# A change to a kernel

A Trainium2 kernel in raw Bass. Each change is traced through the code before it is run; then its result is given, and at the end why.

## The inputs

From the reference program:

~~~python
D_MODEL = 1024
BATCH = 1
SEQ = 256
DEPTH = 2
D_MIX = D_MODEL
GLA_HEADS = 4
GLA_DK = 64
GLA_DV = 128
GLA_QK = GLA_HEADS * GLA_DK
GLA_WIDTH = GLA_HEADS * GLA_DV
GLA_LOWRANK = 16
GLA_TAU = 16.0
GLA_CHUNK = 64
SSD_HEADS = 8
SSD_HEADDIM = 64
SSD_WIDTH = SSD_HEADS * SSD_HEADDIM
SSD_GROUPS = 2
SSD_STATE = 64
SSD_BC = SSD_GROUPS * SSD_STATE
SSD_CONV = 4
SSD_CONV_DIM = SSD_WIDTH + 2 * SSD_BC
SSD_CHUNK = 128
D_FF = 3584
N_EXPERTS = 8
TOP_K = 2
EPS = 1e-6
IN_SIZES = (GLA_QK, GLA_QK, GLA_WIDTH, GLA_WIDTH, GLA_LOWRANK,
            SSD_WIDTH, SSD_WIDTH, SSD_BC, SSD_BC, SSD_HEADS)
IN_SPLITS = [int(s) for s in np.cumsum(IN_SIZES)[:-1]]
D_IN_PROJ = int(sum(IN_SIZES))
DEPTH_2 = 1
GRID_W = 64
CTX_LEN = 256
N_MOD = 6
D_HY = 512
HY_ORDER = 2
HY_BANDS = 16
HY_EMB = 1 + 2 * HY_BANDS
HY_FFN = 64
HY_DECAY_TARGET = 1e-2
HY_FAST_PCT = 0.3
HY_SLOW_PCT = 1.5
NA_HEADS = 8
HEAD_DIM = 64
D_NA = NA_HEADS * HEAD_DIM
WIN_ROWS = 8
WIN_COLS = 16
ROPE_THETA = 10000.0
def setup_inputs(seed=0):
    out = dict(first_inputs(seed))
    for name, value in second_inputs(seed + 1).items():
        if name != "x":
            out[name + "_2"] = value
    return out
def setup_inputs(seed=0):
    import zlib
    import numpy as np
    out = dict(_drawn_inputs(seed))
    spreads = {}
    factors = {'gla_norm_w': 3.875,
     'conv_b': 3.036,
     'ssd_norm_w': 3.441,
     'norm1_g_2': 3.35,
     'b_in_2': 2.815,
     'hy_conv_b_2': 3.485,
     'hy_f1_b_2': 4.127,
     'hy_f2_b_2': 3.364,
     'hy_f3_b_2': 3.024,
     'hy_sin_freq_2': 6.095,
     'q_norm_g_2': 8.0,
     'k_norm_g_2': 22.097,
     'na_rpb_2': 64.0,
     'norm2_g_2': 8.0,
     'peer_u_2': 2.783}
    for name, (base, spread) in spreads.items():
        noise = np.random.default_rng([zlib.crc32(name.encode()), seed]).standard_normal(out[name].shape)
        drawn = base * np.exp(spread * noise) if base else spread * noise
        out[name] = jnp.asarray(drawn.astype(out[name].dtype))
    for name, factor in factors.items():
        out[name] = (out[name] * factor).astype(out[name].dtype)
    return out
~~~

## The kernel

This version passes the check below. Parts that the changes do not touch are left out, as marked.

~~~python
import math
from collections import deque
from contextlib import ExitStack
from itertools import chain
import numpy as np
import concourse.bass as bass
from concourse import mybir
ALU = mybir.AluOpType
ACT = mybir.ActivationFunctionType
AX = mybir.AxisListType
F32 = mybir.dt.float32
U32 = mybir.dt.uint32
# ... lines 13 to 15 left out
D = 1024
L = 256
EPS = 1e-6
SLOT = 4096
NSLOT = 5
ARENA = 22848
NHIGH = 6
BIG = -3.0e38
def layout(items):
    at, out = 0, {}
# ... lines 26 to 40 left out
HC, NHC = layout([("C", 512), ("S", 512), ("CI", 512), ("SI", 512), ("dec", 1024), ("ropeC", 256),
# ... lines 42 to 55 left out
        self.sems, self.at, self.counting = sems, {}, True
# ... lines 57 to 62 left out
    def mark(self, inst, name=None):
        inst.then_inc(self.sem, 1)
        self.n[self.name] += 1
        if name is not None:
            self.at[name] = self.now
        return inst
# ... lines 69 to 75 left out
        self.banks, self.emptied = banks, {}
        self.restart()
    def restart(self):
        self.n, self.held, self.bank, self.before = {}, {}, {}, {}
    def place(self, name, among=range(8)):
        n = self.n.get(among, 0)
        i, self.n[among] = among[n % len(among)], n + 1
        self.before[name], self.held[i], self.bank[name] = self.held.get(i), name, self.banks[i]
# ... lines 84 to 88 left out
        self.bufs, self.halves, self.sems = bufs, halves, sems
        self.emptied, self.loaded, self.buf, self.slot, self.half = {}, {}, {}, {}, {}
        self.restart()
    def restart(self):
        self.n, self.order, self.held, self.before = 0, list(range(len(self.bufs))), {}, {}
# ... lines 94 to 96 left out
        self.before[name] = list(dict.fromkeys(self.held[h] for h in halves if h in self.held))
# ... lines 98 to 115 left out
HALF = (4, 5, 6, 7)
# ... lines 117 to 131 left out
def program(nc, T):
    with ExitStack() as ctx:
        def sb(name, n, dt=F32):
            return ctx.enter_context(nc.sbuf_tensor(name, [128, n], dt))[:, :]
        def sem(name):
            return ctx.enter_context(nc.semaphore(name))
        P = Count({s: sem(f"pe_{s}") for s in STAGES})
        V = Count({s: sem(f"dve_{s}") for s in STAGES})
        A = Count({s: sem(f"act_{s}") for s in STAGES})
# ... lines 141 to 144 left out
        xT = sb("xT", 2048).rearrange("p (k t) -> p k t", k=8)
        mods = sb("mods", 4 * 48)
        small = sb("small", 32)
        accb = sb("accb", 1024)
        selb = sb("sel", 1024)
        with ExitStack() as stage:
            hflat = stage.enter_context(nc.sbuf_tensor("h", [128, 2048], F32))[:, :]
            slots = [stage.enter_context(nc.sbuf_tensor(f"ring{i}", [128, SLOT], F32))[:, :] for i in range(NSLOT)]
            arena = stage.enter_context(nc.sbuf_tensor("arena", [128, ARENA], F32))[:, :]
        hflat_r = sb("h_r", 2048, F32R)
        slots_r = [sb(f"ring_r{i}", SLOT, F32R) for i in range(NSLOT)]
        arena_r = sb("arena_r", ARENA, F32R)
        hT = hflat.rearrange("p (k t) -> p k t", k=8)
# ... lines 158 to 161 left out
        psum = ctx.enter_context(nc.psum_tensor("ps", [128, 4096], F32))[:, :]
        ps = Psum([psum[:, 512 * i:512 * i + 512] for i in range(8)])
        in_pv, in_x, in_cs, in_wide, in_sel, in_ms = [(sem(f"{n}_loaded"), 16) for n in
# ... lines 165 to 167 left out
        in_ctx, in_hc = (sem("ctx_loaded"), 16), (sem("hc_loaded"), 16)
        out_stored = (sem("out_stored"), 16)
        def pvc(name, i=0, n=1, rows=128):
            o = PV[name][0] + i
            return pv[0:rows, o:o + n]
# ... lines 173 to 180 left out
        def v4(x, k):
            return x.rearrange("p (k t) -> p k t", k=k)
        class Arena:
            def __init__(self, limit=ARENA):
                self.at, self.limit = 0, limit
            def __call__(self, n):
                a, self.at = self.at, self.at + n
                assert self.at <= self.limit, (self.at, self.limit)
                return arena[:, a:a + n]
        ident, ones, bones = cst("ident"), cst("ones"), cst("bones")
# ... lines 191 to 196 stand in the diff
                self.names = [self.name]
                self.bias, self.outs, self.waste = bias, outs, waste
# ... lines 199 to 244 left out
        def ffn_memory():
            buf, m = Arena(ARENA - 3336), Views()
            def both(n):
                o = buf.at
# ... lines 249 to 255 stand in the diff
            m.h = v4(buf(2048), 8)
            m.hh, m.hl = v4(hflat_r, 8), v4(arena_r[:, at:at + 2048], 8)
# ... lines 258 to 282 left out
        def second_memory():
# ... lines 284 to 304 left out
            m.filt, m.gate = filt, v4(filt, 16)
            m.kp = v4(zs[:, 4 * 258:4 * 258 + 2048], 8)
            m.kcp = v4(fb_, 8)
            m.yna, m.sq = v4(ctx_[:, 0:1024], 4), v4(ctx_[:, 1024:2048], 4)
            m.rr = v4(arena[:, ARENA - NHC:ARENA - NHC + 1024], 4)
            hct = arena[:, ARENA - NHC + 1024:ARENA - NHC + 2048]
            m.tmpb, m.st = hct[:, 0:256], hct[:, 256:264]
            kn_, kc_ = (x.rearrange("p k t -> p (k t)") for x in (m.kn, m.kc))
            m.sc = [kn_[:, 0:512], kn_[:, 512:1024]]
# ... lines 314 to 345 left out
        mx, fm, mo, se2, pr = mixer_memory(), ffn_memory(), moe_memory(), second_memory(), peer_memory()
# ... lines 347 to 372 left out
        def acc(m):
            return ps.banks[m // 2][:, 256 * (m % 2):256 * (m % 2) + 256]
        def half(b, j):
            return b[:, 256 * j:256 * j + 256]
        def sp(e):
            def load(name, src, rows=128):
                base, loaded = ring.place(name)
                for used in ring.free(name):
                    e.wait_ge(*used)
                e.dma_start(base[0:rows, 0:src.shape[1]], src).then_inc(loaded, 16)
# ... lines 383 to 389 left out
            e.dma_start(xT, T["xT"].rearrange("p (k t) -> p k t", k=8)).then_inc(in_x[0], 16)
# ... lines 391 to 426 left out
            e.wait_ge(*P["moe done"])
            e.wait_ge(*V["moe done"])
            e.wait_ge(*A["moe done"])
            n0 = list(ring.bytes)
            with e.If(e.value_load(mo.over, min_val=0, max_val=1)):
                experts(1)
# ... lines 433 to 445 stand in the diff
            load("bias", T["bias"])
            kept = ring.slot["bias"]
            ring.order, ring.n = [(kept + 1 + i) % NSLOT for i in range(NSLOT - 1)], 0
            hidden = list(behind["second"])
# ... lines 450 to 465 left out
            e.dma_start(T["out"].rearrange("(k p) t -> p k t", p=128), xT).then_inc(out_stored[0], 16)
            e.wait_ge(*out_stored)
        def pe(e):
            def bank(name, among=range(8)):
                b = ps.place(name, among)
                if ps.free(name):
                    e.wait_ge(*ps.free(name))
                return b
            def summed(out, pairs):
                for i, (a, b) in enumerate(pairs):
                    last = e.matmul(out, a, b, start=(i == 0), stop=(i == len(pairs) - 1))
                return last
# ... lines 478 to 484 left out
            def three(out, xs, ws, start, stop):
                e.matmul(out, xs[0], ws[0], start=start, stop=False, skip_group_check=True)
                e.matmul(out, xs[0], ws[1], start=False, stop=False, skip_group_check=True)
                return e.matmul(out, xs[1], ws[0], start=False, stop=stop, skip_group_check=True)
            def arrived(name):
                e.wait_ge(*ring.loaded[name])
            def done(name):
                ring.emptied[name] = P.now
            def proj(tile, c0, nch, rhs, name, among=range(8)):
                for m0 in range(0, nch, 2):
                    b = bank((*name, m0 // 2), among)
                    for j in range(2):
# ... lines 497 to 506 stand in the diff
            P.stage("ada")
            e.wait_ge(*in_cs)
            norm(("norm1", 0))
            def mixer(l):
                m = mx
                P.stage(f"mix{l}")
# ... lines 513 to 520 stand in the diff
                done(("w_in", l, "rest"))
                b = bank(("la", l))
                e.wait_ge(*in_wide)
                e.wait_ge(*V["alr", l])
# ... lines 525 to 637 left out
                for n in range(2):
                    arrived(("w_out", l, n))
                    tile = cols_of(("w_out", l, n))
                    for mm in range(4 * n, 4 * n + 4):
                        c = 128 * (mm - 4 * n)
# ... lines 643 to 651 stand in the diff
                    for mm in range(4 * n, 4 * n + 4):
                        c = 128 * (mm - 4 * n)
                        for k in range(4, 8):
# ... lines 655 to 661 stand in the diff
                    bank(("ff", i), (i,))
                def split(*unit):
                    e.wait_ge(*V["low", unit])
                    return fm.high[dense_at[unit] % NHIGH], ring_low[ring.half[unit]]
                def down(f):
                    e.wait_ge(*V["ff low", f, 3])
                    for h in range(2):
                        high, low = (v4(p, 2) for p in split("down", f, h))
                        for j in range(2):
                            acts = fm.acth[f % 2][:, 2 * h + j, :], fm.actl[f % 2][:, 2 * h + j, :]
# ... lines 672 to 679 stand in the diff
                    high, low = (v4(p, 8) for p in split(w, f, j // 2))
                    c = slice(128 * (j % 2), 128 * (j % 2) + 128)
                    for k in range(8):
                        if f == 0 and j == 0 and w == "gate":
                            e.wait_ge(*V["h low", k])
# ... lines 685 to 687 left out
                for f in range(7):
                    for j in range(4):
# ... lines 690 to 692 left out
                        if j % 2:
                            done(("gate", f, j // 2))
# ... lines 695 to 709 stand in the diff
                        b = bank(("htm", t, q))
                        P.mark(turned(b, [hT[:, 4 * q + k, 128 * t:128 * t + 128] for k in range(4)]),
# ... lines 712 to 717 left out
            def experts(turn):
# ... lines 719 to 731 left out
                def split(unit):
                    e.wait_ge(*V["low", unit])
                    return m.high[unit_at[unit] % NHIGH], ring_low[ring.half[unit]]
# ... lines 735 to 744 left out
                def down(i):
                    x, f = divmod(i, 7)
                    if f == 0:
                        for n in range(2):
                            bank(("my", turn, x, n), (3 + n,))
                    e.wait_ge(*V["act low", turn, i])
                    for h in range(2):
                        high, low = (v4(p, 2) for p in split(("md", turn, i, h)))
                        for j in range(2):
                            acts = m.ath[:, 2 * h + j, :], m.atl[:, 2 * h + j, :]
                            for n in range(2):
                                c = slice(512 * n, 512 * n + 512)
                                last = three(ps.banks[3 + n], acts, (high[:, j, c], low[:, j, c]),
                                             f == 0 and h == 0 and j == 0, f == 6 and h == 1 and j == 1)
                        P.mark(last, ("md", turn, i, h))
                        done(("md", turn, i, h))
# ... lines 761 to 770 left out
                for i in range(56):
                    x, f = divmod(i, 7)
                    if f == 0:
                        e.wait_ge(*V["xg low", turn, x])
# ... lines 775 to 787 left out
                down(55)
# ... lines 789 to 798 stand in the diff
            experts(0)
            P.at["moe done"] = P.now
            e.wait_ge(*V["moe done"])
            e.wait_ge(*A["moe done"])
# ... lines 803 to 815 left out
            def piece(c0, i, n, rhs, ready):
                def f():
                    if i == 0:
# ... lines 819 to 828 stand in the diff
                return f
            def piece_tm(i, rhs, ready):
                def f():
                    if i == 0:
# ... lines 833 to 839 stand in the diff
                    if i == 3:
# ... lines 841 to 848 left out
            for i, (wname, rows) in enumerate((("f1w", 33), ("f2w", 64), ("f3w", 64))):
# ... lines 850 to 852 left out
                src = hcc("feats", rows=33) if i == 0 else m.ha[0:64, :]
# ... lines 854 to 930 left out
            for i, (h, t) in enumerate(its):
                b = bank(("turn", i))
                e.wait_ge(*V["scaled", i])
# ... lines 934 to 964 left out
            def query(h, quarters=range(4)):
                tile = cols_of(("w_pq", h // 2))
# ... lines 967 to 976 stand in the diff
# ... lines 977 to 1001 left out
            for t in range(2):
                for q in range(2):
                    bank(("peer", t, q), (2 * t + q,))
                for n in range(32):
# ... lines 1006 to 1012 left out
                    for j in range(4):
                        rows = row_buffer(4 * g + j)[0]
                        for c in range(8):
                            last = e.matmul(ps.banks[2 * t + c // 4][:, 128 * (c % 4):128 * (c % 4) + 128],
                                            rows[:, 1024 + 128 * c:1152 + 128 * c], m.diag[g % 2][:, j, :],
                                            start=(n == 0 and j == 0 and c % 4 == 0), stop=(n == 31 and j == 3),
                                            skip_group_check=True)
# ... lines 1020 to 1022 left out
        def dve(e):
            def v(inst, name=None):
                V.mark(inst, name)
                e.wait_ge(*V.now)
            def emptied(name):
                ps.emptied[name] = V.now
# ... lines 1029 to 1051 stand in the diff
                    if name == ("norm2", 0) and k:
                        h_low(k - 1)
                if name == ("norm2", 0):
                    h_low(7)
            def h_low(k):
                e.wait_ge(*A["h high", k])
                v(e.scalar_tensor_tensor(fm.hl[:, k, :], fm.h[:, k, :], mod[0][:, 24 + k:25 + k],
                                         fm.hh[:, k, :].bitcast(F32), ALU.add, ALU.subtract), ("h low", k))
            def dense_low(*unit):
# ... lines 1061 to 1068 stand in the diff
                    tile = v4(ring.buf[name], n)
                    e.wait_ge(*ring.loaded[name])
                    e.wait_ge(*A[t.ready])
# ... lines 1072 to 1078 left out
            def some(pieces, n):
# ... lines 1080 to 1088 stand in the diff
                m = mx
                V.stage(f"mix{l}")
                hidden = chain.from_iterable(ada(t) for t in behind[f"mix{l}"])
                b = taken(("alr", l))
                v(e.tensor_copy(m.alr[0:16, :], b[0:16, 0:256]), ("alr", l))
# ... lines 1094 to 1194 left out
                for n in range(3):
# ... lines 1196 to 1198 left out
                    for h in range(4):
                        r = slice(64 * (h % 2), 64 * (h % 2) + 64)
                        at = 256 * (h // 2) + 128 * (h % 2)
                        src = b[r, at:at + 128]
# ... lines 1203 to 1219 left out
                for g in range(2):
                    r = slice(64 * g, 64 * g + 64)
# ... lines 1222 to 1232 stand in the diff
                for c in range(4):
                    b = taken(("y", l, c))
                    v(e.scalar_tensor_tensor(m.yT[:, c, :], m.xc[:, c, :], pvc(f"d_skip{l}", c), b[:, 0:256],
# ... lines 1236 to 1258 stand in the diff
                        dense_low("down", f - 1, 1)
                    if f > 1:
                        e.wait_ge(*P["down", f - 2])
                    for j in range(4):
# ... lines 1263 to 1267 left out
                        e.wait_ge(*A["ff high", f, j])
                        v(e.tensor_tensor(fm.actl[f % 2][:, j, :], fm.sil[:, j, :],
                                          fm.acth[f % 2][:, j, :].bitcast(F32), ALU.subtract), ("ff low", f, j))
                        if j % 2 and f < 6:
                            dense_low("gate", f + 1, j // 2)
                            dense_low("up", f + 1, j // 2)
# ... lines 1274 to 1285 stand in the diff
                v(e.tensor_copy(m.lg, taken("router")[:, 0:16]))
# ... lines 1287 to 1462 left out
                      ("conv in", 1) if o == 0 else "hyena done")
# ... lines 1464 to 1472 stand in the diff
                for p in range(2):
                    b = taken(("rope", x, p))
                    two, r2 = xx[:, 2 * p:2 * p + 2, :], m.rr[:, 2 * p:2 * p + 2, :]
                    v(e.tensor_tensor(r2, v4(b, 2), rope[1], ALU.mult))
                    emptied(("rope", x, p))
                    v(e.tensor_tensor(two, two, rope[0], ALU.mult))
                    v(e.tensor_tensor(two, two, r2, ALU.add))
            e.wait_ge(*G["kp zero"])
            for h in range(8):
                r = slice(64 * (h % 2), 64 * (h % 2) + 64)
                v(e.tensor_copy(m.kp[r, h, :], m.kn[r, h // 2, :]), "kp")
# ... lines 1484 to 1497 left out
            def scaled(i):
# ... lines 1499 to 1501 left out
                v(e.tensor_scalar(p_, p_, m.st[:, c3 + 2:c3 + 3], None, ALU.mult), ("scaled", i))
            e.wait_ge(*ring.loaded["bias"])
# ... lines 1504 to 1506 left out
            hidden = chain.from_iterable(ada(t) for t in behind["second"])
# ... lines 1508 to 1525 left out
            for n in range(2):
# ... lines 1527 to 1535 stand in the diff
            def top16(vals, out_v, out_i):
# ... lines 1537 to 1608 left out
        def act(e):
            def a(out, src, func, name=None, **kw):
                A.mark(e.activation(out, src, func, **kw), name)
                e.wait_ge(*A.now)
            def emptied(name):
                ps.emptied[name] = A.now
# ... lines 1615 to 1636 stand in the diff
                if n >= NHIGH:
                    e.wait_ge(*ring.emptied[dense[n - NHIGH]])
                a(fm.high[n % NHIGH], ring.buf[unit], ACT.Copy, ("high", unit))
# ... lines 1640 to 1642 left out
            A.stage("ada")
# ... lines 1644 to 1649 stand in the diff
                e.wait_ge(*V["dt", l])
# ... lines 1651 to 1695 left out
                for p in range(2):
# ... lines 1697 to 1712 stand in the diff
                        dense_high("down", f - 1, 1)
                    if f > 1:
                        e.wait_ge(*P["down", f - 2])
                    for j in range(4):
                        b = taken(("gu", f, j))
                        if f:
                            e.wait_ge(*V["ff low", f - 1, j])
# ... lines 1720 to 1725 left out
                    if f == 0:
                        e.wait_ge(*in_c2)
                        for cond in (cond1, cond2):
# ... lines 1729 to 1734 stand in the diff
                e.wait_ge(*in_c2_again)
# ... lines 1736 to 1743 left out
            def experts(turn):
# ... lines 1745 to 1751 left out
                def high(w, i, h):
# ... lines 1753 to 1755 left out
                    if n >= NHIGH:
                        e.wait_ge(*P[units[n - NHIGH]])
# ... lines 1758 to 1763 left out
                def down(x):
                    e.wait_ge(*P["md", turn, 7 * x + 6, 1])
                    if x:
                        e.wait_ge(*P["mout", turn, x - 1, 3])
                    for n in range(2):
                        a(m.ysb[:, 512 * n:512 * n + 512], ps.bank["my", turn, x, n], ACT.Copy, ("ysb", turn, x))
                        emptied(("my", turn, x, n))
# ... lines 1771 to 1795 left out
                high("md", 55, 0)
# ... lines 1797 to 1814 stand in the diff
            experts(0)
            A.at["moe done"] = A.now
            e.wait_ge(*P["moe done"])
            e.wait_ge(*V["moe done"])
            A.stage("moe2")
            with e.If(e.value_load(mo.over, min_val=0, max_val=1)):
                experts(1)
# ... lines 1822 to 1833 stand in the diff
            def biased(c0, i, dst, col):
# ... lines 1835 to 1847 left out
            pieces += [biased(1536, i, m.qn, 12) for i in range(2)]
# ... lines 1849 to 1856 stand in the diff
                fill()
# ... lines 1858 to 1870 left out
            pieces = [biased(3072 + 512 * n, i, m.gate[:, 4 * n:4 * n + 4, :], 24 + 4 * n)
                      for n in range(4) for i in range(2)]
# ... lines 1873 to 1879 stand in the diff
            for h in range(8):
# ... lines 1881 to 1907 left out
# ... lines 1908 to 1917 stand in the diff
# ... lines 1918 to 1924 left out
            def exp_gates(t, h):
                gate = m.gate[t][:, 16 * h:16 * h + 16]
# ... lines 1927 to 1951 left out
        def pool(e):
            def g(inst, name=None):
                G.mark(inst, name)
                e.wait_ge(*G.now)
# ... lines 1956 to 1962 stand in the diff
# ... lines 1963 to 1965 left out
            e.wait_ge(*V["first done"])
# ... lines 1967 to 2087 left out
    r, qc, i, kc = np.arange(4), np.arange(64), np.arange(4), np.arange(64)
    dr = (i[None, :] - r[:, None] + 7)[:, None, :, None]
    dcx = (np.clip(kc[None, :] - qc[:, None], -15, 15) + 15)[None, :, None, :]
    bias = x["na_rpb_2"][0][:, dr, dcx].reshape(8, 2, 128, 256).transpose(2, 1, 0, 3).reshape(128, 4096)
# ... lines 2092 to 2117 left out
        for name, at in (("qk", 0), ("v", 512), ("g", 1024), ("z", 1552), ("xs", 2064)):
# ... lines 2119 to 2121 left out
    ins, T = {}, {}
# ... lines 2123 to 2125 left out
        T[name] = nc.dram_tensor(f"in_{name}", a.shape, mybir.dt.from_np(a.dtype), kind="ExternalInput").ap()
# ... lines 2127 to 2130 left out
~~~

## The check

Each version is built for the chip and then run in the instruction-level simulator with its race detector on. The run must end, and the outputs must be finite and agree with the reference within bounds. A version can fail by a data race, a semaphore race, a deadlock, NaN or inf, wrong values, a read of memory that it has not written, or a refusal by the build. The simulator fills memory that was never written with NaN and refuses most reads of bytes that still belong to an earlier tile. The race detector takes semaphore waits and drains, with what follows from them, as order. Queue order serves between TensorE's matmuls and transposes, except in the row-tile case below; on another engine it does not order a compute instruction's write after an earlier compute instruction's read, whatever the distance. It also counts as data races, when nothing orders them, two engines on one PSUM bank and 32-partition quadrant, reads included; two matmuls from different row tiles of one tiling mode into one bank and quadrant; and two Pool instructions in which different Q7 cores both read or both write the same 16 partitions, the cores being counted from each operand's start partition. A wait on an engine's compute instruction covers its earlier compute instructions. Most reads of SBUF or PSUM bytes last written under another tensor's name are refused, padding included.

## Change 1, to the kernel above

~~~diff
--- before.py
+++ after.py
@@ -191,6 +191,7 @@
         m2 = mods[:, 96:192].rearrange("p (c m) -> p c m", c=2)
         mod = [mods[:, 0:48], mods[:, 48:96], m2[:, 0, :], m2[:, 1, :]]
         scr_end = arena[:, ARENA - 3336:ARENA - 1024]
+        eps, spare = small[:, 26:27], small[:, 27:28]
         class Ada:
             def __init__(self, name, w, n, s, ready, bias, outs, waste):
                 self.name, self.w, self.n, self.s, self.ready = (name, n), w[n], n, s, ready
@@ -249,7 +250,7 @@
                 buf(2 * n)
                 return arena_r[:, o:o + n], arena_r[:, o + n:o + 2 * n]
             buf(NHIGH * 2048)
-            m.high = [arena_r[:, 2048 * i:2048 * i + 2048] for i in range(NHIGH)]
+            m.high = [arena_r[:, 2048 * i:2048 * i + 2048] for i in (2, 3, 4, 5, 0, 1)]
             acts = [both(1024) for _ in range(2)]
             m.acth, m.actl = ([v4(x[i], 4) for x in acts] for i in range(2))
             at = buf.at
@@ -433,13 +434,13 @@
             with e.Else():
                 for s, (at, to) in enumerate(zip(n0, ring.bytes)):
                     e.sem_inc(ring.sems[s], to - at)
+            for n in range(2):
+                load(("w_in2", 512 * n), T["w_in2"][n])
             e.wait_ge(*P["norm done"])
             e.wait_ge(*V["first done"])
             e.wait_ge(*A["norm done"])
             e.dma_start(hc, T["hc"]).then_inc(in_hc[0], 16)
             e.dma_start(se2.ctxT, T["ctxT"].rearrange("(k p) t -> p k t", p=128)).then_inc(in_ctx[0], 16)
-            for n in range(2):
-                load(("w_in2", 512 * n), T["w_in2"][n])
             load("f4", T["f4w"], 64)
             for n in range(2, 8):
                 load(("w_in2", 512 * n), T["w_in2"][n])
@@ -497,10 +498,23 @@
                         c = c0 + 128 * (m0 + j)
                         last = summed(half(b, j), [(tile[:, k, c:c + 128], rhs[:, k, :]) for k in range(8)])
                     P.mark(last, (*name, m0 // 2))
-            def norm(name, n=8):
-                b = bank(name)
-                e.wait_ge(*A[name, "squares"])
-                P.mark(summed(b[:, 0:256], [(ones, sq_of[name][:, k, :]) for k in range(n)]), name)
+            def norm_sum(name, p, among=HALF):
+                if p == 0:
+                    bank(name, among)
+                e.wait_ge(*A[name, "squares", p])
+                for k in (2 * p, 2 * p + 1):
+                    last = e.matmul(ps.bank[name][:, 0:256], ones, sq_of[name][:, k, :], start=(k == 0),
+                                    stop=(k == 7), skip_group_check=True)
+                if p == 3:
+                    P.mark(last, name)
+            def norm(name):
+                for p in range(4):
+                    norm_sum(name, p, range(8))
+            def summed_as(out, pairs, name):
+                for i, (a, b) in enumerate(pairs):
+                    e.wait_ge(*A[name, i])
+                    last = e.matmul(out, a, b, start=(i == 0), stop=(i == len(pairs) - 1))
+                return last
             sq_of = {n: v4(s[:, 0:2048], 8) for n, s in (
                 (("norm1", 0), scr_end), (("norm1", 1), scr_end), (("norm2", 0), scr_end), (("norm2", 1), scr_end),
                 ("final", scr_end), ("norm_x", se2.scr), ("norm_ctx", se2.scr), ("norm_peer", pr.scr))}
@@ -513,8 +527,8 @@
                 arrived(("w_in", l, "rest"))
                 tile = cols_of(("w_in", l, "rest"), 280)
                 b = bank(("alr", l))
-                e.wait_ge(*A["hT", "norm1", l])
-                P.mark(summed(b[0:16, 0:256], [(tile[:, k, 264:280], hT[:, k, :]) for k in range(8)]), ("alr", l))
+                P.mark(summed_as(b[0:16, 0:256], [(tile[:, k, 264:280], hT[:, k, :]) for k in range(8)],
+                                 ("hT", "norm1", l)), ("alr", l))
                 b = bank(("dt", l))
                 P.mark(summed(b[0:8, 0:256], [(tile[:, k, 256:264], hT[:, k, :]) for k in range(8)]), ("dt", l))
                 proj(tile, 0, 2, hT, ("bc", l))
@@ -643,9 +657,10 @@
                         for k in range(4):
                             e.matmul(acc(mm), tile[:, k, c:c + 128], m.merged[:, k, :],
                                      start=(k == 0 and mm % 2 == 0), stop=False, skip_group_check=True)
-                b = bank(("ynorm", l), HALF)
-                e.wait_ge(*A["ysq", l])
-                P.mark(summed(b[:, 0:256], [(ones, m.ysq[:, k, :]) for k in range(4)]), ("ynorm", l))
+                    if n == 0:
+                        b = bank(("ynorm", l), HALF)
+                        e.wait_ge(*A["ysq", l])
+                        P.mark(summed(b[:, 0:256], [(ones, m.ysq[:, k, :]) for k in range(4)]), ("ynorm", l))
                 e.wait_ge(*V["merged", l])
                 for n in range(2):
                     tile = cols_of(("w_out", l, n))
@@ -655,7 +670,10 @@
                             last = e.matmul(acc(mm), tile[:, k, c:c + 128], m.merged[:, k, :], start=False,
                                             stop=(k == 7), skip_group_check=True)
                         P.mark(last, ("mix", l, mm))
+                        if mm % 2 and mm > 1:
+                            norm_sum(("norm2", l), mm // 2 - 1)
                     done(("w_out", l, n))
+                norm_sum(("norm2", l), 3)
             def dense_ffn():
                 P.stage("ffn0")
                 for i in range(4):
@@ -672,8 +690,7 @@
                             for m in range(8):
                                 c = slice(128 * m, 128 * m + 128)
                                 last = three(acc(m), (high[:, j, c], low[:, j, c]), acts,
-                                             f == 0 and h == 0 and j == 0 and m % 2 == 0,
-                                             f == 6 and h == 1 and j == 1)
+                                             f == 0 and h == 0 and j == 0 and m % 2 == 0, False)
                         P.mark(last, ("down", f))
                         done(("down", f, h))
                 def first(w, f, j, out):
@@ -695,15 +712,27 @@
                             done(("up", f, j // 2))
                     if f:
                         down(f - 1)
-                down(6)
+                e.wait_ge(*V["ff low", 6, 3])
+                halves = [[v4(p, 2) for p in split("down", 6, h)] for h in range(2)]
+                for m in range(8):
+                    c = slice(128 * m, 128 * m + 128)
+                    for j in range(4):
+                        high, low = (x[:, j % 2, c] for x in halves[j // 2])
+                        last = three(acc(m), (high, low), (fm.acth[0][:, j, :], fm.actl[0][:, j, :]), False, j == 3)
+                    P.mark(last, ("ff", m))
+                    if m % 2 and m > 1:
+                        norm_sum(("norm1", 1), m // 2 - 1)
+                for h in range(2):
+                    done(("down", 6, h))
+                norm_sum(("norm1", 1), 3)
             def route():
                 m = mo
                 P.stage("moe")
                 b = bank("router")
-                e.wait_ge(*A["hT", "norm2", 1])
                 for t in range(2):
-                    last = summed(b[:, 8 * t:8 * t + 8],
-                                  [(hT[:, k, 128 * t:128 * t + 128], m.rw[:, k, :]) for k in range(8)])
+                    last = summed_as(b[:, 8 * t:8 * t + 8],
+                                     [(hT[:, k, 128 * t:128 * t + 128], m.rw[:, k, :]) for k in range(8)],
+                                     ("hT", "norm2", 1))
                 P.mark(last, "router")
                 for t in range(2):
                     for q in range(2):
@@ -789,10 +818,7 @@
                 combine(7, (0, 1, 2, 3))
             for l in range(2):
                 P.stage(f"norm{l}")
-                if l:
-                    norm(("norm1", l))
                 mixer(l)
-                norm(("norm2", l))
                 if l == 0:
                     dense_ffn()
             route()
@@ -819,10 +845,9 @@
                         arrived(("w_in2", c0))
                     tile = cols_of(("w_in2", c0))
                     b = bank(("p2", c0, i))
-                    e.wait_ge(*A[ready])
                     for j in range(2):
                         c = 128 * (2 * (i % 2) + j)
-                        last = summed(half(b, j), [(tile[:, k, c:c + 128], rhs[:, k, :]) for k in range(8)])
+                        last = summed_as(half(b, j), [(tile[:, k, c:c + 128], rhs[:, k, :]) for k in range(8)], ready)
                     P.mark(last, ("p2", c0, i))
                     if i == n - 1:
                         done(("w_in2", c0))
@@ -833,7 +858,7 @@
                         arrived(("w_in2", 2560))
                     tile = cols_of(("w_in2", 2560))
                     b = bank(("p2", 2560, i))
-                    e.wait_ge(*A[ready])
+                    e.wait_ge(*A[ready, 7])
                     t = i % 2
                     P.mark(summed(b, [(rhs[:, k, 128 * t:128 * t + 128], tile[:, k, :]) for k in range(8)]
                                     + [(ones[0:1, :], pvc("bv", 0, 512, rows=1))]), ("p2", 2560, i))
@@ -967,10 +992,11 @@
                 for i in quarters:
                     if i == 0:
                         arrived(("w_pq", h // 2))
-                        e.wait_ge(*A["hT peer"])
                         bank(("pq", h), ASIDE)
                     c, out = 256 * (h % 2) + 128 * (i // 2), half(ps.bank["pq", h], i // 2)
                     for k in range(4 * (i % 2), 4 * (i % 2) + 4):
+                        if h == 0:
+                            e.wait_ge(*A["hT peer", k])
                         last = e.matmul(out, tile[:, k, c:c + 128], hT[:, k, :], start=(k == 0), stop=(k == 7))
                 if i == 3:
                     P.mark(last, ("pq", h))
@@ -1029,23 +1055,17 @@
             def taken(name):
                 e.wait_ge(*P[name])
                 return ps.bank[name]
-            def rstd(name, src, scale, out):
-                v(e.tensor_scalar(out, src, scale, EPS, ALU.mult, ALU.add))
-                emptied(name)
+            def rstd(name, out):
+                e.wait_ge(*A["root", name])
                 v(e.reciprocal(out, out), ("rstd", name))
             def norm(name, src, g, sc, dst, scratch, first=False):
                 r, gs = scratch[:, 2048:2304], scratch[:, 2304:2312]
-                if name == ("norm2", 0):
-                    dense_low("gate", 0, 0)
-                if not first:
-                    rstd(name, taken(name)[:, 0:256], 1.0 / D, r)
-                if name == ("norm2", 0):
-                    dense_low("up", 0, 0)
-                e.wait_ge(*A["root", name])
                 if sc is None:
                     v(e.tensor_copy(gs, g))
                 else:
                     v(e.scalar_tensor_tensor(gs, sc, 1.0, g, ALU.add, ALU.mult))
+                if not first:
+                    rstd(name, r)
                 for k in range(8):
                     v(e.scalar_tensor_tensor(dst[:, k, :], src[:, k, :], gs[:, k:k + 1], r, ALU.mult, ALU.mult),
                       ("scaled", name, k))
@@ -1061,8 +1081,8 @@
                 e.wait_ge(*A["high", unit])
                 v(e.tensor_tensor(ring_low[ring.half[unit]], ring.buf[unit],
                                   fm.high[dense_at[unit] % NHIGH].bitcast(F32), ALU.subtract), ("low", unit))
-            def residual(src, gate, m):
-                v(e.scalar_tensor_tensor(xT[:, m, :], src, gate[:, m:m + 1], xT[:, m, :], ALU.mult, ALU.add))
+            def residual(src, gate, m, name=None):
+                v(e.scalar_tensor_tensor(xT[:, m, :], src, gate[:, m:m + 1], xT[:, m, :], ALU.mult, ALU.add), name)
             def ada(t):
                 n = 4 // len(t.names)
                 for h, name in enumerate(t.names):
@@ -1080,9 +1100,10 @@
                 for _ in range(n):
                     next(pieces, None)
             V.stage("ada")
+            v(e.memset(eps, EPS), "eps")
             e.wait_ge(*in_pv)
             some(ada(ada0[0]), 4)
-            rstd(("norm1", 0), taken(("norm1", 0))[:, 0:256], 1.0 / D, scr_end[:, 2048:2304])
+            rstd(("norm1", 0), scr_end[:, 2048:2304])
             for t in ada0[1:4]:
                 some(ada(t), 4)
             def mixer(l):
@@ -1222,11 +1243,9 @@
                     v(e.tensor_copy(m.s1[r, 4 * g:4 * g + 4, :],
                                     b[r, 256 * g:256 * g + 256].rearrange("p (h q) -> p h q", h=4)), ("s1", l))
                 emptied(("s1", l))
-                some(hidden, 2)
+                some(hidden, 6)
                 for p in range(2):
-                    b = taken(("onorm", l, p))
-                    rstd(("onorm", l, p), v4(b, 2), 1.0 / 128, m.orr[:, 2 * p:2 * p + 2, :])
-                e.wait_ge(*A["root", ("onorm", l, 1)])
+                    rstd(("onorm", l, p), m.orr[:, 2 * p:2 * p + 2, :])
                 v(e.scalar_tensor_tensor(m.oT, m.oT, pvc(f"gla_norm_w{l}"), m.orr, ALU.mult, ALU.mult))
                 e.wait_ge(*A["g", l])
                 v(e.tensor_tensor(m.merged[:, 0:4, :], m.oT, m.gT, ALU.mult), ("merged o", l))
@@ -1236,23 +1255,24 @@
                                              ALU.mult, ALU.add))
                     emptied(("y", l, c))
                     v(e.tensor_tensor(m.yT[:, c, :], m.yT[:, c, :], m.zT[:, c, :], ALU.mult), ("y", l))
-                rstd(("ynorm", l), taken(("ynorm", l))[:, 0:256], 1.0 / 512, m.rr1)
-                e.wait_ge(*A["root", ("ynorm", l)])
+                some(hidden, 99)
+                rstd(("ynorm", l), m.rr1)
                 for c in range(4):
                     v(e.scalar_tensor_tensor(m.merged[:, 4 + c, :], m.yT[:, c, :], pvc(f"ssd_norm_w{l}", c), m.rr1,
                                              ALU.mult, ALU.mult), ("merged", l))
-                some(hidden, 24)
+                if l == 0:
+                    dense_low("gate", 0, 0)
+                    dense_low("up", 0, 0)
                 for i in range(4):
                     e.wait_ge(*P["mix", l, 2 * i + 1])
                     for mm in (2 * i, 2 * i + 1):
-                        residual(acc(mm), mod[l][:, 16:24], mm)
+                        residual(acc(mm), mod[l][:, 16:24], mm, ("x", "mix", l, i))
                     emptied(("mix", l, i))
-                V.at["x", "mix", l] = V.now
+                    if l == 0 and i < 2:
+                        dense_low(("gate", "up")[i], 0, 1)
             def dense_ffn():
                 V.stage("ffn0")
                 hidden = chain.from_iterable(ada(t) for t in behind["ffn0"])
-                dense_low("gate", 0, 1)
-                dense_low("up", 0, 1)
                 for f in range(7):
                     if f:
                         dense_low("down", f - 1, 0)
@@ -1274,12 +1294,10 @@
                 some(hidden, 99)
                 dense_low("down", 6, 0)
                 dense_low("down", 6, 1)
-                e.wait_ge(*P["down", 6])
                 for m in range(8):
-                    residual(acc(m), mod[0][:, 40:48], m)
-                for i in range(4):
-                    emptied(("ff", i))
-                V.at["x", "ffn"] = V.now
+                    e.wait_ge(*P["ff", m | 1])
+                    residual(acc(m), mod[0][:, 40:48], m, ("x", "ffn", m // 2))
+                    emptied(("ff", m // 2))
             def route():
                 m = mo
                 V.stage("moe")
@@ -1464,9 +1482,7 @@
             rope = [hcc(n).unsqueeze(1).to_broadcast([128, 2, 256]) for n in ("ropeC", "ropeS")]
             for x, xx, g in (("q", m.qn, "qg"), ("k", m.kn, "kg"), ("kc", m.kc, "kg")):
                 for p in range(2):
-                    b = taken(("qknorm", x, p))
-                    rstd(("qknorm", x, p), v4(b, 2), 1.0 / 64, m.rr[:, 2 * p:2 * p + 2, :])
-                e.wait_ge(*A["root", ("qknorm", x, 1)])
+                    rstd(("qknorm", x, p), m.rr[:, 2 * p:2 * p + 2, :])
                 v(e.scalar_tensor_tensor(xx, xx, pvc(g), m.rr, ALU.mult, ALU.mult), ("normed", x))
                 if x == "kc":
                     continue
@@ -1527,9 +1543,8 @@
                 for p in range(2):
                     b = taken(("mix2", n, p))
                     for j in range(2):
-                        residual(half(b, j), mod[2][:, 16:24], 4 * n + 2 * p + j)
+                        residual(half(b, j), mod[2][:, 16:24], 4 * n + 2 * p + j, ("x", "second", 2 * n + p))
                     emptied(("mix2", n, p))
-            V.at["x", "second"] = V.now
             m = pr
             V.stage("peer")
             norm("norm_peer", xT, pvc("norm2_g", 0, 8), mod[2][:, 32:40], hT, m.scr)
@@ -1615,22 +1630,25 @@
             def taken(name):
                 e.wait_ge(*P[name])
                 return ps.bank[name]
-            def root(name, out):
-                e.wait_ge(*V["rstd", name])
-                a(out, out, ACT.Sqrt, ("root", name))
-            def norm(name, src, sh, dst, scratch, done):
-                a(v4(scratch[:, 0:2048], 8), src, ACT.Square, (name, "squares"))
-                if name == ("norm2", 0):
-                    dense_high("gate", 0, 0)
-                    dense_high("up", 0, 0)
-                root(name, scratch[:, 2048:2304])
+            def root(name, src, n, out):
+                e.wait_ge(*P[name])
+                a(out, src, ACT.Sqrt, ("root", name), scale=1.0 / n, bias=eps)
+                emptied(name)
+            def table(func):
+                a(spare, eps, func)
+            def norm(name, src, ready, sh, dst, scratch, done):
+                squares = v4(scratch[:, 0:2048], 8)
+                for p in range(4):
+                    e.wait_ge(*ready(p))
+                    a(squares[:, 2 * p:2 * p + 2, :], src[:, 2 * p:2 * p + 2, :], ACT.Square, (name, "squares", p))
+                root(name, ps.bank[name][:, 0:256], D, scratch[:, 2048:2304])
                 if sh is not None:
                     for k in range(8):
                         e.wait_ge(*V["scaled", name, k])
                         if name == ("norm2", 0):
                             a(fm.hh[:, k, :], dst[:, k, :], ACT.Identity, ("h high", k), bias=sh[:, k:k + 1])
                         else:
-                            a(dst[:, k, :], dst[:, k, :], ACT.Identity, done, bias=sh[:, k:k + 1])
+                            a(dst[:, k, :], dst[:, k, :], ACT.Identity, (done, k), bias=sh[:, k:k + 1])
             def dense_high(*unit):
                 n = dense_at[unit]
                 e.wait_ge(*ring.loaded[unit])
@@ -1644,6 +1662,7 @@
             e.wait_ge(*in_pv)
             e.wait_ge(*in_c)
             a(cond0, cond0, ACT.Silu, "silu c")
+            e.wait_ge(*V["eps"])
             def mixer(l):
                 m = mx
                 A.stage(f"mix{l}")
@@ -1697,16 +1716,19 @@
                     a(m.gT[:, 2 * p:2 * p + 2, :], v4(taken(("g", l, p)), 2), ACT.Silu, ("g", l))
                     emptied(("g", l, p))
                 for p in range(2):
-                    root(("onorm", l, p), m.orr[:, 2 * p:2 * p + 2, :])
+                    root(("onorm", l, p), v4(ps.bank["onorm", l, p], 2), 128, m.orr[:, 2 * p:2 * p + 2, :])
                 e.wait_ge(*V["y", l])
                 a(m.ysq, m.yT, ACT.Square, ("ysq", l))
-                root(("ynorm", l), m.rr1)
+                root(("ynorm", l), ps.bank["ynorm", l][:, 0:256], 512, m.rr1)
+                if l == 0:
+                    for h in range(2):
+                        dense_high("gate", 0, h)
+                        dense_high("up", 0, h)
             def dense_ffn():
                 A.stage("ffn0")
                 for cond, src in ((cond1, T["cond"][1]), (cond2, T["cond"][2])):
                     e.dma_start(cond, src).then_inc(in_c2[0], 16)
-                dense_high("gate", 0, 1)
-                dense_high("up", 0, 1)
+                table(ACT.Silu)
                 for f in range(7):
                     if f:
                         dense_high("down", f - 1, 0)
@@ -1729,6 +1751,7 @@
                             a(cond, cond, ACT.Silu, "silu c2")
                 dense_high("down", 6, 0)
                 dense_high("down", 6, 1)
+                table(ACT.Sqrt)
             def route():
                 m = mo
                 A.stage("moe")
@@ -1797,18 +1820,18 @@
                 high("md", 55, 1)
                 act_high(55)
                 down(7)
+                table(ACT.Sqrt)
             for l in range(2):
                 A.stage(f"norm{l}")
-                if l == 0:
-                    e.wait_ge(*in_x)
-                else:
-                    e.wait_ge(*V["x", "ffn"])
-                norm(("norm1", l), xT, mod[l][:, 0:8], hT, scr_end, ("hT", "norm1", l))
+                norm(("norm1", l), xT, lambda p: V["x", "ffn", p] if l else in_x, mod[l][:, 0:8], hT, scr_end,
+                     ("hT", "norm1", l))
+                table(ACT.Exp)
                 mixer(l)
-                e.wait_ge(*V["x", "mix", l])
                 if l:
+                    e.wait_ge(*V["x", "mix", l, 3])
                     e.dma_start(accb, T["cond"][1]).then_inc(in_c2_again[0], 16)
-                norm(("norm2", l), xT, mod[l][:, 24:32], hT if l else fm.h, scr_end, ("hT", "norm2", l))
+                norm(("norm2", l), xT, lambda p: V["x", "mix", l, p], mod[l][:, 24:32], hT if l else fm.h, scr_end,
+                     ("hT", "norm2", l))
                 if l == 0:
                     dense_ffn()
             route()
@@ -1822,12 +1845,10 @@
             with e.Else():
                 e.sem_inc(A.sem, A.n["moe2"])
             A.stage("second")
-            e.wait_ge(*V["x", "moe"])
-            norm("final", xT, None, xT, scr_end, None)
+            norm("final", xT, lambda p: V["x", "moe"], None, xT, scr_end, None)
             A.at["norm done"] = A.now
             m = se2
-            e.wait_ge(*V["first done"])
-            norm("norm_x", xT, mod[2][:, 0:8], hT, m.scr, "hT x")
+            norm("norm_x", xT, lambda p: V["scaled", "final", 2 * p + 1], mod[2][:, 0:8], hT, m.scr, "hT x")
             def fill():
                 if pieces:
                     pieces.pop(0)()
@@ -1849,8 +1870,7 @@
             pieces += [biased(2048, i, m.kn if i < 2 else m.kc, 16) for i in range(4)]
             pieces += [values(i, m.v_tm if i < 2 else m.vc_tm) for i in range(4)]
             fill()
-            e.wait_ge(*in_ctx)
-            norm("norm_ctx", m.ctxT, mod[3][:, 0:8], m.ctxT, m.scr, "hT ctx")
+            norm("norm_ctx", m.ctxT, lambda p: in_ctx, mod[3][:, 0:8], m.ctxT, m.scr, "hT ctx")
             for i in range(3):
                 e.wait_ge(*V["phase", i])
                 a(m.ha[0:64, :], m.ha[0:64, :], ACT.Sin, ("sin", i))
@@ -1873,7 +1893,7 @@
             for x, xx in (("q", m.qn), ("k", m.kn), ("kc", m.kc)):
                 a(m.sq, xx, ACT.Square, ("qksq", x))
                 for p in range(2):
-                    root(("qknorm", x, p), m.rr[:, 2 * p:2 * p + 2, :])
+                    root(("qknorm", x, p), v4(ps.bank["qknorm", x, p], 2), 64, m.rr[:, 2 * p:2 * p + 2, :])
                 fill()
             e.wait_ge(*G["kcp zero"])
             e.wait_ge(*V["normed", "kc"])
@@ -1908,10 +1928,10 @@
             while pieces:
                 fill()
             a(m.filt, m.filt, ACT.Sigmoid, "sigmoid")
+            table(ACT.Sqrt)
             m = pr
             A.stage("peer")
-            e.wait_ge(*V["x", "second"])
-            norm("norm_peer", xT, mod[2][:, 24:32], hT, m.scr, "hT peer")
+            norm("norm_peer", xT, lambda p: V["x", "second", p], mod[2][:, 24:32], hT, m.scr, "hT peer")
             def query(h):
                 b = taken(("pq", h))
                 if h > 1:
@@ -1956,7 +1976,7 @@
             m = mx
             for l in range(2):
                 G.stage(f"mix{l}")
-                e.wait_ge(*A["hT", "norm1", l])
+                e.wait_ge(*A[("hT", "norm1", l), 7])
                 for z in (m.xbc[:, :, 0:3], m.kep, m.bpad, m.gm, m.ktp, m.attm, m.spad):
                     g(e.memset(z, 0.0), ("zero", l))
                 e.wait_ge(*V["ktp", l])
~~~

### Trace

1. The diff in order.
   - `eps, spare` are columns 26 and 27 of `small`; `fm.high` is rotated to (2,3,4,5,0,1).
   - SP issues the first two `w_in2` loads before its three "norm done"/"first done" waits.
   - PE: `norm_sum` adds squares in pairs, by default in a bank of HALF; `summed_as` waits per chunk; `ynorm` moves before the second half of `w_out`; norm2 is folded into `mixer`; down(6) is unrolled by output chunk with marks `("ff", m)`; norm1 of layer 1 is folded in there.
   - DVE: `rstd` keeps only the reciprocal; `gs` is written earlier; residuals carry names; `dense_low` for f=0 moves into `mixer`; ada work moves ahead of the `ynorm` reciprocal.
   - ACT: `root` reads PSUM directly with scale and bias and writes the destination itself; `table` calls are added; squares come in four pairs; `dense_high` for f=0 moves into `mixer`.
   - Pool waits for chunk 7 of hT.

2. `eps`. DVE runs `v(e.memset(eps, EPS), "eps")`, and ACT does `e.wait_ge(*V["eps"])` before its first norm. `spare` is only written by `table`, and `a` waits for `A.now` after each call. A [128,1] SBUF bias and an immediate scale are legal for ACTIVATE, which per the Trainium skill (ScalarE: Activation LUTs) computes func(scale*in+bias). For `norm1` that is sqrt(sum/1024 + 1e-6), then the reciprocal: the same value. Any other users of columns 26 and 27 would be in lines left out.

3. `norm_sum` in `mixer`. Does it cycle? At mm=3 PE waits for `A["norm2", l, squares, 0]`; ACT waits for `V["x","mix",l,0]`; DVE waits for `P["mix", l, 1]`, already marked. At mm=5 the pair is 1 and needs P["mix",l,3]; at mm=7 it is 2 and needs mark 5; the trailing call p=3 needs mark 7. Each has been issued. The HALF banks 4..7 are disjoint from acc banks 0..3. For layer 0 ACT also waits for the loads of gate and up units first; the SP order is left out, so slot pressure there is not decided.

4. The last down. `("ff", m)` is marked for m=0..7; DVE waits for `P["ff", m | 1]`, so for m=0 and 1 it waits for mark 1, after which PE no longer writes bank 0. For m=6 and 7 it is mark 7 and bank 3. start is False throughout f=6, and f=0 opened each bank at even m. `("x","ffn", m // 2)` ends at the second residual of the pair, which covers both chunks squared by ACT. This closes on bank and value.

5. Final and norm_x. ACT squares chunks 2p and 2p+1 of xT after `V["scaled","final",2*p+1]`, and DVE has then written both. The squares go to `se2.scr` while DVE still reads r in `scr_end`. `hc` loads into the arena's tail and stays live beside norm_x, and its listed parts already exceed 3336 columns, so a scratch clear of `hc` is clear of `scr_end`; the exact address is left out. The early `w_in2` loads still wait on `ring.free`, and their order in the ring is unchanged.

6. The destination of `root`. The old order was: DVE wrote `out` in `rstd`, then ACT waited for `V["rstd", name]` and took the root in place. The new `root` is
   `e.wait_ge(*P[name])`
   `a(out, src, ACT.Sqrt, ...)`.
   The wait on DVE has gone, so every destination needs another line ordering it after DVE's earlier use. For `m.rr1`, P["ynorm"] follows `ysq`, which follows V["y", l]. For `m.orr`, the chain lies partly in left-out lines. For norm scratch, ACT waits through "scaled" or the later residual names.

7. `m.rr` in the q/k norms has one buffer for three turns. ACT turn q: `qksq` q, root (q,0) into rr[:,0:2], root (q,1) into rr[:,2:4], `fill()`. Turn k: Square of kn into `m.sq`, then root (k,0) and root (k,1) into the same columns. What holds root (k,1) back from DVE's turn q?

8. DVE turn q: reciprocals of rr, then `scalar_tensor_tensor(xx, xx, pvc(g), m.rr, ...)` marked ("normed","q"). After that, for p=0 and p=1: `two, r2 = xx[...], m.rr[:, 2 * p:2 * p + 2, :]`, `v(tensor_tensor(r2, v4(b, 2), rope[1]))`, `emptied(("rope", x, p))`, `two*rope[0]`, and `two + r2`. So rr is the rope's temporary as well, written and read after "normed". At p=1 the last reader of rr[:,2:4] is the add, two instructions after the emptied mark.

9. Could PE carry the order? PE may wait for ("normed","q") before rope q, and a bank for qknorm k might wait for ("rope","q",1) emptied. Both values precede the add at p=1. That add has no name, and nothing records V between it and turn k. The next DVE instruction is the reciprocal of (k,0), which itself waits for `A["root", ("qknorm","k",0)]`. A wait whose value covers the add must name it or something later. The next named mark, rstd (k,0), needs only root (k,0); could root (k,1) depend on it? ACT's lines between root (k,0) and root (k,1) hold only the wait on `P["qknorm","k",1]`, and the norm's sums need squares of kn, not reciprocals. The two kn sums come from one `m.sq` written before root (k,0), so no printed line brings rstd (k,0) in.

10. Even if some left-out line did so for p=1, root (k,0) writes rr[:,0:2], which the p=0 add reads; only a bank-reuse wait on ("rope","q",1) or a later piece could cover that one. `fill()` waits for a projection's P and brings no V value beyond those.

11. Turn kc repeats the pattern: root (kc,p) overwrites rr while DVE may be roping k. If ACT's write lands between the DVE multiply into r2 and the add, q or k is also wrong. The Trainium skill's overview calls the engines independent, ordered only by semaphores, so ACT's own queue gives nothing against DVE.

12. Weighing. Steps 3 and 5 leave address and slot questions to unseen lines and show no fault. Steps 7 to 9 show an ACT write of `m.rr` against DVE's rope read and write, with the removed `V["rstd"]` wait as the only former order. The detector works from order, not timing, so a data race on `m.rr` is the forecast.

Verdict before the run: it fails with a data race (chance of passing: 5 in 100).

### Result

The version deadlocked.

~~~text
DeadlockException: Deadlock detected!
simulate(): machine quiescent with 44 timeline(s) still parked — deadlock:
  core 0 I-20301: parked on SemWait { wait: SyncWait { sync_type: semaphore, id: 105, ant_name: Some("pe_mix1"), wait_mode: sem_ge_imm, wait_value: Some(47), wait_reg: None }, receive_overhead_ns: 7 }
  core 0 I-269: parked on SemWait { wait: SyncWait { sync_type: semaphore, id: 105, ant_name: Some("pe_mix1"), wait_mode: sem_ge_imm, wait_value: Some(49), wait_reg: None }, receive_overhead_ns: 0 }
  core 0 I-27405: parked on SemWait { wait: SyncWait { sync_type: semaphore, id: 115, ant_name: Some("dve_mix1"), wait_mode: sem_ge_imm, wait_value: Some(159), wait_reg: None }, receive_overhead_ns: 4 }
  core 0 I-32761: parked on SemWait { wait: SyncWait { sync_type: semaphore, id: 118, ant_name: Some("dve_second"), wait_mode: sem_ge_imm, wait_value: Some(10), wait_reg: None }, receive_overhead_ns: 35 }
  core 0 I-4690: parked on SemWait { wait: SyncWait { sync_type: semaphore, id: 125, ant_name: Some("act_mix1"), wait_mode: sem_ge_imm, wait_value: Some(45), wait_reg: None }, receive_overhead_ns: 29 }
[cut]
~~~

## Trying a fix

The report, cut at its end, shows a cycle in `mix1`. For layer 1 ACT waits for `V["x", "mix", l, 3]` before `norm2`; this is likely `dve_mix1` 159. That residual needs `P["mix", 1, 7]`. PE, after the mark of mm=3, calls `norm_sum` with p=0 and waits for squares 0, likely `act_mix1` 45, which ACT issues after its wait. DVE then waits for mark 5, likely `pe_mix1` 47; mark 7 would be 49. Layer 0 skips the wait, and step 3 overlooked it. A repair can let the squares start while the load of `accb` keeps its full wait. Placed after `norm2`, the load follows `ready(3)`, whatever `accb` served before. Apart from this, steps 7 to 11 found `m.rr` unordered; the rope's add gets a name for ACT to await.

~~~diff
--- before.py
+++ after.py
@@ -1493,5 +1493,5 @@
                     emptied(("rope", x, p))
                     v(e.tensor_tensor(two, two, rope[0], ALU.mult))
-                    v(e.tensor_tensor(two, two, r2, ALU.add))
+                    v(e.tensor_tensor(two, two, r2, ALU.add), ("roped", x))
             e.wait_ge(*G["kp zero"])
             for h in range(8):
@@ -1828,9 +1828,8 @@
                 table(ACT.Exp)
                 mixer(l)
-                if l:
-                    e.wait_ge(*V["x", "mix", l, 3])
-                    e.dma_start(accb, T["cond"][1]).then_inc(in_c2_again[0], 16)
                 norm(("norm2", l), xT, lambda p: V["x", "mix", l, p], mod[l][:, 24:32], hT if l else fm.h, scr_end,
                      ("hT", "norm2", l))
+                if l:
+                    e.dma_start(accb, T["cond"][1]).then_inc(in_c2_again[0], 16)
                 if l == 0:
                     dense_ffn()
@@ -1893,4 +1892,6 @@
             for x, xx in (("q", m.qn), ("k", m.kn), ("kc", m.kc)):
                 a(m.sq, xx, ACT.Square, ("qksq", x))
+                if x != "q":
+                    e.wait_ge(*V["roped", {"k": "q", "kc": "k"}[x]])
                 for p in range(2):
                     root(("qknorm", x, p), v4(ps.bank["qknorm", x, p], 2), 64, m.rr[:, 2 * p:2 * p + 2, :])
~~~

Squares 0 now needs only the first residual pair, which needs marks already issued, so PE, ACT and DVE advance pair by pair. The load still comes before ACT's wait in `route`. The new wait on `roped` asks no more of DVE than the removed wait on `rstd` did, so it should close no cycle. What remains is scratch overlap in the second block and the peer part, which the deadlock may have hidden and left-out lines decide. Chance of passing: 66 in 100.

The patched version passed the check.

The run confirms that the `mix1` cycle is gone; the patched version was not run on a chip. The move cures the fault and gives up an earlier start of the `accb` load. For layer 1, PE could instead call `norm_sum` after the `w_out` loop, which would lose that interleaving. No run tested the `roped` hunk alone, so neither the race nor its need is proven. The lines in which PE takes the banks and forms the q/k norm sums are left out, so the printed code alone does not decide it either. That wait also holds root (k,0) until the p=1 add.

## Why change 1 failed

The deciding rule comes from the code: each engine runs its own stream in order, so a wait that stands ahead of an instruction holds it back even when that instruction needs less. Before the change PE summed the squares of `norm2` only after the whole mixer, so ACT's wait for the last residual held up nothing that the residuals needed.

The Trainium skill's page on debugging hangs lists unsatisfiable semaphore waits as a cause of a kernel hang, so a chip would hang too.

The trace in hindsight. Step 3 went wrong. It asked "Does it cycle?" and answered with "ACT waits for `V["x","mix",l,0]`", treating both layers as layer 0. The ACT code that calls the norm has `if l:` and `e.wait_ge(*V["x", "mix", l, 3])` before the norm. Step 12 repeats the error when it says that step 3 shows no fault.

The race on `m.rr` in steps 7 to 11 is not shown by the failing run, which stops in `mix1` before that code. The patched version orders those writes and passes, but no run had the cycle cured and the race left in. As a first failure the forecast was wrong even if the race is real.

Step 5 says the listed parts of `hc` exceed 3336 columns. They sum to 4×512 + 1024 + 256 = 3328, so that argument needed the unprinted remainder.

To carry over. When a reduction is interleaved with the work that feeds it, trace each consumer from its caller for every loop index, including waits under `if l:`. A leftover wait for the last item before the first partial result closes a cycle when the engine that makes the later items waits for that result.
